# A change to a kernel

A Trainium2 kernel in Tile. Each change is traced through the code before it is run; then its result is given, and at the end why.

## The inputs

From the reference program:

~~~python
D_MODEL = 1024
BATCH = 1
SEQ = 1024
DEPTH = 1
HEAD_DIM = 64
ATTN_HEADS = 8
RWKV_HEADS = 8
ATTN_WIDTH = ATTN_HEADS * HEAD_DIM
RWKV_WIDTH = RWKV_HEADS * HEAD_DIM
MIX_WIDTH = ATTN_WIDTH + RWKV_WIDTH
DECAY_LORA = 64
ICLR_LORA = 64
GATE_LORA = 128
RWKV_COLS = 3 * RWKV_WIDTH + DECAY_LORA + ICLR_LORA + GATE_LORA
IN_COLS = 3 * ATTN_WIDTH + RWKV_COLS
DILATED_PATTERNS = ((128, 1), (512, 4), (2048, 16))
ATTN_BLOCK = 128
D_FF = -(-8 * D_MODEL // (3 * 256)) * 256
NORM_EPS = 1e-6
LNX_EPS = 64e-5
kernel_name = 'hymba_dilated_attn_rwkv7_swiglu'
_first_inputs = setup_inputs
_narrow_inputs = setup_inputs
~~~

The reference program's inputs, by name, type and shape:

~~~text
x: float32 [1, 1024, 1024]
norm1_g: float32 [1, 1024]
w_in: float32 [1, 1024, 3328]
q_norm_g: float32 [1, 64]
k_norm_g: float32 [1, 64]
attn_out_g: float32 [1, 512]
rwkv_mu: float32 [1, 1792]
w0: float32 [1, 512]
w2: float32 [1, 64, 512]
a0: float32 [1, 512]
a2: float32 [1, 64, 512]
g2: float32 [1, 128, 512]
k_k: float32 [1, 512]
k_a: float32 [1, 512]
r_k: float32 [1, 8, 64]
lnx_g: float32 [1, 512]
lnx_b: float32 [1, 512]
w_out: float32 [1, 1024, 1024]
norm2_g: float32 [1, 1024]
w_gate: float32 [1, 1024, 2816]
w_up: float32 [1, 1024, 2816]
w_down: float32 [1, 2816, 1024]
~~~

## The kernel

This version passes the check below. Parts that the changes do not touch are left out, as marked.

~~~python
import math
from contextlib import ExitStack
import concourse.bass as bass
import concourse.tile as tile
from concourse import mybir
from concourse._compat import with_exitstack
F32 = mybir.dt.float32
F32R = mybir.dt.float32r
AF = mybir.ActivationFunctionType
ALU = mybir.AluOpType
AX = mybir.AxisListType
PSUM = bass.MemoryType.PSUM
DRAM = bass.MemoryType.DRAM
S = 1024
D = 1024
KT = 8
DFF = 2816
NFF = DFF // 128
HB = 512
LC = 64
NC8 = HB // LC
GS = 2
NW = 5
NLAST = 3
KAPPA = -0.5 * math.exp(-0.5)
V_MU, V_W0, V_A0, V_KK, V_KA, V_RK, V_QG, V_KG, NV = 0, 14, 18, 22, 26, 30, 34, 35, 36
C_ID, C_MASK, C_IND, C_SCAN, C_UINIT, NCST = 0, 128, 256, 258, 770, 1026
NFIX = C_MASK
LAG = {"PE": 200, "ACT": 145, "DVE": 140, "POOL": 65, "SP": 900}
OWN = {"PE": 0, "ACT": 100, "DVE": 130, "POOL": 95, "SP": 900}
def bc(ap, shape):
    return ap.broadcast_to(shape)
class Op:
    def __init__(self, eng, name, fn, a, k):
        self.eng, self.name, self.fn, self.a, self.k = eng, name, fn, a, k
class Lane:
    def __init__(self, kind, eng):
        self.kind, self.eng = kind, eng
    def __getattr__(self, name):
        fn = getattr(self.eng, name)
        return lambda *a, **k: Op(self.kind, name, fn, a, k)
class Wait:
    def __init__(self, *marks):
        self.marks = marks
class Mark:
    def __init__(self, mark):
        self.mark = mark
class Get:
    def __init__(self, kind="bank", n=None):
        self.kind, self.n = kind, n
class Free:
    def __init__(self, tag, kind="bank"):
        self.tag, self.kind = tag, kind
class Stream:
    def __init__(self, gen, rank):
        self.gen, self.rank, self.head, self.t, self.done, self.gift = gen, rank, None, 0.0, False, None
class Flow:
    def __init__(self):
        self.now, self.clk, self.marks, self.streams = 0.0, {}, {}, []
        self.slots, self.keys, self.count, self.shared = {}, {}, {}, set()
        self.free = {}
    def tile(self, pool, shape, dtype, name, tag=None, bufs=1):
        tag = tag or name
        t = pool.tile(shape, dtype, name=name, tag=tag, bufs=bufs)
        n = self.count.get((id(pool), tag), 0)
        self.count[id(pool), tag] = n + 1
        self.keys[t.tensor.name] = id(pool), tag, n % bufs
        return t
    def add(self, rank, gen):
        s = Stream(gen, rank)
        s.t = self.now
        self.streams.append(s)
        self.streams.sort(key=lambda s: s.rank)
        return s
    def scan(self, op):
        def size(ap):
            n = 1
            for d in ap.shape[1:]:
                n *= d
            return n
        args = [("out" if i == 0 else "in", v) for i, v in enumerate(op.a)] + list(op.k.items())
        aps = [(k, v) for k, v in args if hasattr(v, "tensor")]
        op.wr = [self.keys[v.tensor.name] for k, v in aps if k in ("out", "accum_out") and v.tensor.name in self.keys]
        op.rd = [self.keys[v.tensor.name] for k, v in aps if k not in ("out", "accum_out") and v.tensor.name in self.keys]
        op.wr += [k for k in op.rd if k[0] in self.shared]
        n = max(size(v) for k, v in aps)
        ptr = sum(hasattr(op.k.get(k), "tensor") for k in ("scale", "bias", "scalar", "scalar1"))
        if op.eng == "PE":
            if op.name == "transpose":
                op.cost = 110
            else:
                n, m, k = size(op.k["out"]), size(op.k["lhsT"]), op.k["lhsT"].shape[0]
                passes = 1 if op.k["lhsT"].dtype != F32 else 2 if max(m, k) <= 64 else 4
                op.cost = 0.4167 * max(n, m) * passes + 3
        elif op.eng == "SP":
            op.bytes = 4 * max(size(v) * v.shape[0] for k, v in aps)
        elif op.eng == "POOL":
            op.cost = (280 if op.k.get("op") == ALU.pow else 100) + 93 * ptr + n * (168 if op.k.get("op") == ALU.pow else
                                            {"tensor_tensor": 2.15, "tensor_copy": 3.4}.get(op.name, 1.1))
        elif op.eng == "ACT":
            op.cost = 95 + 0.83 * n + 93 * ptr + 91 * ("accum_out" in op.k)
        else:
            op.cost = 65 + 1.04 * n + 64 * ptr
    def advance(self, s):
        while s.head is None and not s.done:
            gift, s.gift = s.gift, None
            try:
                s.head = s.gen.send(gift)
            except StopIteration:
                s.done = True
            if isinstance(s.head, Mark):
                self.marks[s.head.mark] = s.t
                s.head = None
            elif isinstance(s.head, Free):
                self.free[s.head.kind][s.head.tag] = s.t
                s.head = None
            elif isinstance(s.head, Op):
                self.scan(s.head)
    def ready(self, s):
        op = s.head
        if isinstance(op, Wait):
            if any(m not in self.marks for m in op.marks):
                return None
            return max(self.marks[m] for m in op.marks)
        if isinstance(op, Get):
            t, n = sorted(self.free[op.kind].values()), op.n or 1
            return t[n - 1] if len(t) >= n else None
        r = self.clk.get(op.eng, 0.0)
        if op.eng == "SP":
            r = max(r, self.clk.get("queues", 0.0) - 3000)
        for keys, which in ((op.rd, 0), (op.wr, 0), (op.wr, 1)):
            for k in keys:
                if k in self.slots:
                    for e, t in self.slots[k][which].items():
                        if e != op.eng or (e == "SP" and (keys is op.rd or which)):
                            r = max(r, t + LAG[e] + (60 if op.eng == "PE" else 0))
                        elif keys is op.rd and which == 0:
                            r = max(r, t + OWN[e])
        return r
    def issue(self, s, r):
        op = s.head
        s.head = None
        if isinstance(op, Wait):
            return
        if isinstance(op, Get):
            free = self.free[op.kind]
            s.gift = sorted(free, key=free.get)[:op.n or 1]
            for tag in s.gift:
                del free[tag]
            if op.n is None:
                s.gift = s.gift[0]
            return
        start = max(r, self.now)
        if op.eng == "SP":
            self.clk["SP"] = start + 475
            end = max(start + 1125, self.clk.get("queues", 0.0)) + op.bytes / 360
            self.clk["queues"] = end
        else:
            self.clk[op.eng] = end = start + op.cost
        for keys, which in ((op.rd, 1), (op.wr, 0)):
            for k in keys:
                self.slots.setdefault(k, ({}, {}))[which][op.eng] = end
        s.t = end + (LAG["SP"] if op.eng == "SP" else 0)
        self.emit(op)
    def emit(self, op):
        op.fn(*op.a, **op.k)
    def run(self, until):
        while True:
            best = None
            for s in self.streams:
                self.advance(s)
            for s in self.streams:
                if s.done:
                    continue
                r = self.ready(s)
                if r is None:
                    continue
                if best is None or r < best[0]:
                    best = r, s
                    if r <= self.now:
                        break
            self.streams = [s for s in self.streams if not s.done]
            if all(s.done for s in until):
                return
            assert best, [(s.gen.__name__, s.head.marks) for s in self.streams if isinstance(s.head, Wait)]
            self.now = max(self.now, best[0])
            self.issue(best[1], best[0])
@with_exitstack
def hymba_kernel(ctx: ExitStack, tc: tile.TileContext, x, w_in, w2a2, g2, w_out, w_gate, w_up,
                 w_down, vecs, norm1_g, norm2_g, attn_out_g, lnx_g, lnx_b, cst, tab, out):
    nc = tc.nc
    ctx.enter_context(tc.manual_schedule())
    flow = Flow()
    ACT, DVE, POOL = Lane("ACT", nc.scalar), Lane("DVE", nc.vector), Lane("POOL", nc.gpsimd)
    PE, SP = Lane("PE", nc.tensor), Lane("SP", nc.sync)
    T = flow.tile
    const = ctx.enter_context(tc.tile_pool(name="const", bufs=1))
    psum = ctx.enter_context(tc.tile_pool(name="psum", bufs=1, space=PSUM))
    dram = ctx.enter_context(tc.tile_pool(name="dram", bufs=1, space=DRAM))
    flow.shared.add(id(psum))
    flow.free["bank"] = {f"bank{i}": 0.0 for i in range(4)}
    def bank(tag):
        return T(psum, [128, 512], F32, tag, bufs=2 if tag == "chain" else 1)
    cs = const.tile([128, NFIX], F32, name="cs")
    vc = const.tile([128, NV], F32, name="vc")
    ident = cs[:, C_ID:C_ID + 128]
    idb = const.tile([64, 64], mybir.dt.bfloat16, name="idb")
    nhalf = const.tile([128, 16], F32, name="nhalf")
    omm = const.tile([128, 14], F32, name="omm")
    w0h = const.tile([128, 8], F32, name="w0h")
    kah = const.tile([128, 8], F32, name="kah")
    indr = const.tile([128, 8], F32, name="indr")
    def col(i):
        return vc[:, i:i + 1]
    qk_d = [[dram.tile([512, S], F32, name=f"{n}{p}_d") for p in "hl"] for n in "qk"]
    rkv_d = dram.tile([1536, S], F32, name="rkv_d")
    v_d = dram.tile([S, 512], F32, name="v_d")
    mix_d = dram.tile([S, 512], F32, name="mix_d")
    def pow_rsqrt(o, i):
        return POOL.tensor_tensor(out=o, in0=i, in1=nhalf[:, 0:o.shape[1]], op=ALU.pow)
    def split(src, hi, lo, eng=DVE):
        yield ACT.activation(hi, src, AF.Copy)
        yield eng.tensor_tensor(out=lo, in0=src, in1=hi.bitcast(F32), op=ALU.subtract)
    def passes(hi_a, lo_a, hi_b, lo_b):
        return ((hi_a, hi_b), (hi_a, lo_b), (lo_a, hi_b))
    def transposes(ps, src, n=4):
        for j in range(n):
            yield PE.transpose(out=ps[:, j * 128:(j + 1) * 128], in_=src[:, j * 128:(j + 1) * 128], identity=ident)
    def transpose_split(src, hi, lo):
        for g in range(2):
            tag = yield Get()
            ps = bank(tag)
            yield from transposes(ps, src[:, 512 * g:512 * g + 512])
            n = 4 // len(hi[g])
            for j, (h, l) in enumerate(zip(hi[g], lo[g])):
                yield from split(ps[:, 128 * n * j:128 * n * j + 128 * n].rearrange("p (k t) -> p k t", k=n), h, l)
            yield Free(tag)
    def mm3(out, a, b, asl, bsl, ks=range(KT)):
        n, last = 0, 3 * len(ks) - 1
        for x_, y_ in passes(*a, *b):
            for k in ks:
                yield PE.matmul(out=out, lhsT=x_[:, k, asl], rhs=y_[:, k, bsl], start=(n == 0), stop=(n == last))
                n += 1
    def norm_T(pool, xt, xn, gbc, hi, lo, e):
        ss = T(pool, [128, 1], F32, f"nss{e}")
        yield ACT.activation(xn, xt, AF.Square, accum_out=ss)
        rs = T(pool, [128, 1], F32, f"nrs{e}")
        yield POOL.tensor_scalar(out=ss, in0=ss, scalar1=1.0 / D, scalar2=1e-6, op0=ALU.mult, op1=ALU.add)
        yield pow_rsqrt(rs, ss)
        yield DVE.scalar_tensor_tensor(out=xn, in0=xt, scalar=rs[:, 0:1], in1=gbc, op0=ALU.mult, op1=ALU.mult)
        yield from transpose_split(xn, hi, lo)
    px = tc.tile_pool(name="px", bufs=1)
    PX = px.__enter__()
    p1 = tc.tile_pool(name="p1", bufs=1)
    P1 = p1.__enter__()
    def inputs(h, q, n):
        if h:
            return [T(P1, [128, 4, HB], F32R, f"xn1{q}{n}")]
        if q == 0:
            return [T(PX, [128, 4, HB], F32R, f"xn0{n}", tag="x0", bufs=2)]
        return [T(PX, [128, 2, HB], F32R, f"xn1{n}{j}", tag="x1", bufs=4) for j in range(2)]
    xin = [[[inputs(h, q, n) for n in "hl"] for q in range(2)] for h in range(2)]
    tc.swap_default_side()
    pr = tc.tile_pool(name="pr", bufs=1)
    PR = pr.__enter__()
    tc.swap_default_side()
    pw = tc.tile_pool(name="pw", bufs=1)
    PW = pw.__enter__()
    rc = PR.tile([128, NCST - NFIX], F32, name="rc")
    smask = rc[:, 0:128]
    ind = rc[:, C_IND - NFIX:C_IND - NFIX + 2]
    w2a2s = PR.tile([128, 512], F32, name="w2a2s")
    g2s = PR.tile([128, 512], F32, name="g2s")
    wa = [T(PR, [128, HB], F32, f"wa{h}") for h in range(2)]
    gl = [T(PR, [128, HB], F32, f"gl{h}") for h in range(2)]
    Ssets = [[T(PR, [128, 128], F32, f"S{i}{p}") for p in range(2)] for i in range(2)]
    xts = {}
    def intake():
        gbc = T(PR, [128, D], F32, "gbc", tag="N")
        xts["g"] = gbc
        for i in range(8):
            tag, bufs = ([("M", 3)] * 3 + [("VS", 2)] * 2 + [("ra", 3)] * 3)[i]
            xts[i] = T(PR, [128, D], F32, "xt", tag=tag, bufs=bufs)
        for i in range(8):
            yield SP.dma_start(xts[i], x[i * 128:(i + 1) * 128, :])
            if i == 0:
                yield SP.dma_start(cs, cst[:, 0:NFIX])
                yield SP.dma_start(gbc, bc(norm1_g, [128, D]))
            yield Mark(("xin", i))
        yield SP.dma_start(vc, vecs)
        yield Mark("vecs")
        yield SP.dma_start(rc, cst[:, NFIX:NCST])
        yield SP.dma_start(w2a2s, w2a2)
        yield SP.dma_start(g2s, g2)
        yield Mark("constants")
    def prepare():
        yield POOL.memset(nhalf, -0.5)
        yield Wait("vecs")
        yield DVE.tensor_scalar(out=omm, in0=vc[:, V_MU:V_MU + 14], scalar1=-1.0, scalar2=1.0, op0=ALU.mult, op1=ALU.add)
        yield DVE.tensor_scalar(out=w0h, in0=vc[:, V_W0:V_W0 + 8], scalar1=0.5, scalar2=None, op0=ALU.mult)
        yield DVE.tensor_scalar(out=kah[:, 0:4], in0=vc[:, V_KA:V_KA + 4], scalar1=0.5, scalar2=None, op0=ALU.mult)
        yield DVE.tensor_scalar(out=kah[:, 4:8], in0=vc[:, V_KA:V_KA + 4], scalar1=-0.5, scalar2=1.0, op0=ALU.mult, op1=ALU.add)
        yield DVE.tensor_copy(idb, cs[0:64, C_ID:C_ID + 64])
        for p in Ssets:
            for s in p:
                yield POOL.memset(s, 0.0)
        yield Wait("constants")
        for b in range(4):
            yield DVE.tensor_scalar(out=indr[:, 2 * b:2 * b + 2], in0=ind, scalar1=col(V_RK + b), scalar2=None, op0=ALU.mult)
        yield Mark("prepared")
    def norms(e):
        for i in range(e, 8, 2):
            h, o = i // 4, 128 * (i % 4)
            xn = T(PR, [128, D], F32, "xn", tag=("kb", "kbT")[e], bufs=1 + e)
            yield Wait(("xin", i))
            yield from norm_T(PR, xts[i], xn, xts["g"], *[[[t[:, :, o:o + 128] for t in xin[h][q][n]] for q in range(2)] for n in range(2)], e)
            yield Mark(("x", i))
    w_in_v = w_in.rearrange("(k p) c -> p k c", p=128)
    blocks = ["wa", "gl"]
    for b in range(4):
        blocks += [("rkv", 4 + b), ("rkv", b), ("rkv", 8 + b)]
    for g in range(4):
        blocks += [("qk", 0, g), ("qk", 1, g), ("v", g)]
    def column(blk):
        if blk == "wa":
            return 1536 + 12 * 128
        if blk == "gl":
            return 1536 + 13 * 128
        if blk[0] == "rkv":
            return 1536 + blk[1] * 128
        if blk[0] == "qk":
            return 512 * blk[1] + 128 * blk[2]
        return 1024 + 128 * blk[1]
    weights, products = {}, {}
    turns = [(u, (0, 1)) for u in range(len(blocks) - NLAST)] + [(u, (h,)) for h in range(2) for u in range(len(blocks) - NLAST, len(blocks))]
    def load_in():
        for n, (u, hs) in enumerate(turns):
            c0 = column(blocks[u])
            for q in range(2):
                raw = T(PW, [128, 4, 128], F32, "inraw", bufs=2)
                yield SP.dma_start(raw, w_in_v[:, 4 * q:4 * q + 4, c0:c0 + 128])
                if 2 * n + q >= 3:
                    yield Wait(("inused", 2 * n + q - 3))
                hi = T(PW, [128, 4, 128], F32R, "inhi", bufs=3)
                lo = T(PW, [128, 4, 128], F32R, "inlo", bufs=3)
                yield from split(raw, hi, lo, POOL)
                weights["in", n, q] = hi, lo
                yield Mark(("inw", n, q))
    def load_weights(pool, srcs, name, rbufs=1, sbufs=2, eng=DVE):
        for u, src in enumerate(srcs):
            raw = T(pool, [128, KT, 128], F32, name + "raw", bufs=rbufs)
            yield SP.dma_start(raw, src)
            if u >= sbufs:
                yield Wait((name, u - sbufs, 1))
            hi = T(pool, [128, KT, 128], F32R, name + "hi", bufs=sbufs)
            lo = T(pool, [128, KT, 128], F32R, name + "lo", bufs=sbufs)
            yield from split(raw, hi, lo, eng)
            weights[name, u] = hi, lo
            yield Mark((name + "w", u))
    def inproj():
        users, m = {}, 0
        for n, (u, hs) in enumerate(turns):
            for q in range(2):
                yield Wait(("inw", n, q))
                for h in hs:
                    if q == 0:
                        mm = m % 2
                        yield Wait(*([("taken",) + users[mm]] if mm in users else []), *([("x", i) for i in range(4 * h, 4 * h + 4)] if u == 0 else []))
                        products[u, h] = bank(f"mm{mm}")
                        users[mm] = u, h
                        m += 1
                    i = 0
                    for a, b in passes(*weights["in", n, q], *xin[h][q]):
                        for k in range(4):
                            yield PE.matmul(out=products[u, h], lhsT=a[:, k, :], rhs=b[k * len(b) // 4][:, k % (4 // len(b)), :], start=(q == 0 and i == 0), stop=(q == 1 and i == 11))
                            i += 1
                    if q:
                        yield Mark(("in", u, h))
                yield Mark(("inused", 2 * n + q))
    lasts = {}
    def feed(h):
        for u, blk in enumerate(blocks):
            yield Wait(("in", u, h))
            ps = products[u, h]
            yield Wait("prepared", "constants")
            if blk in ("wa", "gl") or blk[0] == "rkv":
                c = 12 if blk == "wa" else 13 if blk == "gl" else blk[1]
                t = {"wa": wa, "gl": gl}[blk][h] if blk in ("wa", "gl") else T(PW, [128, HB], F32, f"stage{h}", bufs=2)
                yield ACT.activation(t, ps, AF.Copy, scale=omm[:, c:c + 1])
                yield DVE.scalar_tensor_tensor(out=t[:, 1:], in0=ps[:, 0:HB - 1], scalar=col(V_MU + c), in1=t[:, 1:],
                                               op0=ALU.mult, op1=ALU.add)
                if h == 0:
                    lasts[c] = T(PW, [128, 1], F32, "last", bufs=2)
                    yield DVE.tensor_scalar(out=lasts[c], in0=ps[:, HB - 1:HB], scalar1=col(V_MU + c), scalar2=None, op0=ALU.mult)
                    yield Mark(("last", c))
                yield Mark(("taken", u, h))
                if h == 1:
                    yield Wait(("last", c))
                    yield DVE.tensor_tensor(out=t[:, 0:1], in0=t[:, 0:1], in1=lasts[c], op=ALU.add)
                if blk == "wa":
                    yield ACT.activation(t[0:64, :], t[0:64, :], AF.Tanh)
                    yield Mark(("wa", h))
                elif blk == "gl":
                    yield ACT.activation(t, t, AF.Tanh, scale=0.5)
                    yield POOL.tensor_scalar(out=t, in0=t, scalar1=0.5, scalar2=0.5, op0=ALU.mult, op1=ALU.add)
                    yield Mark(("gl", h))
                else:
                    yield SP.dma_start(rkv_d[c * 128:(c + 1) * 128, h * HB:(h + 1) * HB], t)
                    yield Mark(("rkv", c, h))
            elif blk[0] == "qk":
                _, which, g = blk
                hs = slice(h * HB, (h + 1) * HB)
                sq = T(PW, [128, HB], F32, f"sqf{h}", tag=f"tmpf{h}")
                yield ACT.activation(sq, ps, AF.Square)
                qs = T(PW, [128, HB], F32, f"qs{h}", tag=f"stage{h}", bufs=2)
                yield ACT.activation(qs, ps, AF.Copy, scale=col((V_QG, V_KG)[which]))
                yield Mark(("taken", u, h))
                sm = T(PR, [128, 8], F32, f"smf{h}")
                yield from square_sums(sm, sq)
                yield DVE.tensor_scalar(out=sm, in0=sm, scalar1=1.0 / 64, scalar2=1e-6, op0=ALU.mult, op1=ALU.add)
                rs = T(PR, [128, 8], F32, f"rsf{h}")
                yield pow_rsqrt(rs, sm)
                if which == 0:
                    yield POOL.tensor_scalar(out=rs, in0=rs, scalar1=0.125, scalar2=None, op0=ALU.mult)
                ex = T(PW, [128, 8, 64], F32, f"exf{h}", tag=f"tmpf{h}")
                yield from head_spread(rs, ex)
                tag = yield Get()
                rb = bank(tag)
                yield from transposes(rb, ex.rearrange("p a b -> p (a b)"))
                yield DVE.tensor_tensor(out=qs, in0=qs, in1=rb, op=ALU.mult)
                yield Free(tag)
                qh = T(PW, [128, HB], F32R, f"qh{h}", tag=f"tmpf{h}")
                yield ACT.activation(qh, qs, AF.Copy)
                yield POOL.tensor_tensor(out=qs.bitcast(F32R), in0=qs, in1=qh.bitcast(F32), op=ALU.subtract)
                yield SP.dma_start(qk_d[which][0][128 * g:128 * g + 128, hs], qh.bitcast(F32))
                yield SP.dma_start(qk_d[which][1][128 * g:128 * g + 128, hs], qs)
                yield Mark(("qk", which, g, h))
            else:
                g = blk[1]
                vf = T(PW, [128, HB], F32, f"vf{h}", tag=f"stage{h}", bufs=2)
                yield ACT.activation(vf, ps, AF.Copy)
                yield Mark(("taken", u, h))
                tag = yield Get()
                pt = bank(tag)
                yield from transposes(pt, vf)
                vo = T(PW, [128, 4, 128], F32, f"vo{h}", tag=f"stage{h}", bufs=2)
                yield ACT.activation(vo, pt.rearrange("p (j d) -> p j d", j=4), AF.Copy)
                yield Free(tag)
                yield SP.dma_start(v_d[h * HB:(h + 1) * HB, 128 * g:128 * g + 128].rearrange("(j p) c -> p j c", p=128), vo)
                yield Mark(("v", g, h))
    def head_sums(ps, sq, ind=ind):
        for j in range(4):
            yield PE.matmul(out=ps[:, 2 * j:2 * j + 2], lhsT=sq[:, j * 128:(j + 1) * 128], rhs=ind, start=True, stop=True)
    def square_sums(sm, sq):
        tag = yield Get()
        ps = bank(tag)
        yield from transposes(ps, sq)
        yield DVE.tensor_reduce(out=sm, in_=ps.rearrange("p (a d) -> p a d", d=64), axis=AX.X, op=ALU.add)
        yield Free(tag)
    def head_spread(rs, ex):
        yield ACT.activation(ex, bc(rs.rearrange("p (a b) -> p a b", b=1), [128, 8, 64]), AF.Copy)
    uinit = rc[:, C_UINIT - NFIX:C_UINIT - NFIX + 256].rearrange("p (i t) -> p i t", i=8)
    units = {}
    ulist = [(0, 0), (1, 0), (0, 1), (2, 0), (1, 1), (3, 0), (2, 1), (3, 1)]
    def rt(name, shape, bufs=1, tag=None):
        return T(PR, shape, F32, name, tag=tag, bufs=bufs)
    def decays():
        for n in range(8):
            b, hf = ulist[n]
            if n == 0:
                yield Wait(("x", 7), ("x", 6), "prepared", "constants")
            else:
                yield Wait(("kb", n - 1))
            cu = rt("cu", [128, HB])
            ta = rt("ta", [128, HB])
            yield Wait(("wa", hf))
            tag = yield Get()
            zw = bank(tag)
            yield PE.matmul(out=zw, lhsT=w2a2s[0:64, b * 128:(b + 1) * 128], rhs=wa[hf][0:64, :], start=True, stop=True)
            yield ACT.activation(cu, zw, AF.Tanh, scale=0.5, bias=w0h[:, b:b + 1])
            yield POOL.tensor_scalar(out=cu, in0=cu, scalar1=KAPPA, scalar2=KAPPA, op0=ALU.mult, op1=ALU.add)
            za = bank(tag)
            yield PE.matmul(out=za, lhsT=w2a2s[64:128, b * 128:(b + 1) * 128], rhs=wa[hf][64:128, :], start=True, stop=True)
            yield ACT.activation(ta, za, AF.Tanh, scale=0.5, bias=w0h[:, 4 + b:5 + b])
            yield Free(tag)
            units[n] = u = {"ta": ta}
            yield Mark(("ta", n))
            sc = rc[:, C_SCAN - NFIX:C_SCAN - NFIX + HB]
            ccv = cu.rearrange("p (c l) -> p c l", c=NC8)
            yield DVE.tensor_tensor_scan(out=cu, data0=sc, data1=cu, initial=0.0, op0=ALU.mult, op1=ALU.add)
            u["E"] = E = rt("E", [128, NC8, LC + 1])
            yield ACT.activation(E[:, :, 1:LC + 1], ccv, AF.Exp)
            yield POOL.memset(E[:, :, 0:1], 1.0)
            u["Ei"] = Ei = rt("Ei", [128, HB])
            yield ACT.activation(Ei, cu, AF.Exp, scale=-1.0)
            yield Mark(("E", n))
    def keys():
        for n in range(8):
            b, hf = ulist[n]
            if n:
                yield Wait(("kb", n - 1), ("bonus", n - 1))
            else:
                yield Wait(("x", 7), ("x", 6), "prepared", "constants")
            rx, kx = [rt(nm, [128, HB]) for nm in ("rx", "kx")]
            for i, t in ((1, kx), (0, rx)):
                yield Wait(("rkv", 4 * i + b, hf))
                yield SP.dma_start(t, rkv_d[(4 * i + b) * 128:(4 * i + b + 1) * 128, hf * HB:(hf + 1) * HB])
            sq = rt("sq", [128, HB], tag="tmpprep")
            yield ACT.activation(sq, kx, AF.Square, scale=col(V_KK + b))
            sm = rt("sm", [128, 8])
            yield from square_sums(sm, sq)
            yield DVE.tensor_scalar(out=sm, in0=sm, scalar1=1e-24, scalar2=None, op0=ALU.max)
            rs = rt("rs", [128, 8])
            yield pow_rsqrt(rs, sm)
            yield Wait(("ta", n))
            u = units[n]
            ta = u["ta"]
            m = rt("m", [128, HB], tag="tmpprep")
            yield POOL.tensor_scalar(out=m, in0=ta, scalar1=kah[:, b:b + 1], scalar2=kah[:, 4 + b:5 + b], op0=ALU.mult, op1=ALU.add)
            k2 = rt("k2", [128, HB])
            yield DVE.tensor_tensor(out=k2, in0=kx, in1=m, op=ALU.mult)
            ex = rt("ex", [128, 8, 64], tag="tmpprep")
            yield from head_spread(rs, ex)
            tag = yield Get()
            rb = bank(tag)
            yield from transposes(rb, ex.rearrange("p a b -> p (a b)"))
            kkn = rt("kkn", [128, HB])
            yield DVE.scalar_tensor_tensor(out=kkn, in0=kx, scalar=col(V_KK + b), in1=rb, op0=ALU.mult, op1=ALU.mult)
            yield Free(tag)
            u.update(rx=rx, k2=k2, kkn=kkn)
            yield Mark(("keys", n))
    def scoring():
        for n in range(8):
            b, hf = ulist[n]
            yield Wait(("E", n), ("keys", n))
            u = units[n]
            E, Ei, rx, k2, kkn, ta = (u[k] for k in ("E", "Ei", "rx", "k2", "kkn", "ta"))
            Eiv = Ei.rearrange("p (c l) -> p c l", c=NC8)
            kknv = kkn.rearrange("p (c l) -> p c l", c=NC8)
            if n >= 3:
                yield Wait(("chain", n - 3))
            if n:
                yield Wait(("kbT", n - 1))
            ec = rt("ec", [128, NC8], bufs=3)
            ra = rt("ra", [128, NC8, 128], bufs=3)
            kb = rt("kb", [128, NC8, 128])
            yield DVE.tensor_tensor(out=ra[:, :, LC:], in0=kknv, in1=E[:, :, 0:LC], op=ALU.mult)
            yield DVE.scalar_tensor_tensor(out=kkn, in0=ta, scalar=1.0, in1=kkn, op0=ALU.add, op1=ALU.mult)
            yield DVE.tensor_tensor(out=ra[:, :, 0:LC], in0=rx.rearrange("p (c l) -> p c l", c=NC8), in1=E[:, :, 1:], op=ALU.mult)
            yield POOL.tensor_copy(ec, E[:, :, LC:LC + 1].rearrange("p c a -> p (c a)"))
            yield DVE.scalar_tensor_tensor(out=kb[:, :, LC:], in0=kknv, scalar=-0.5, in1=Eiv, op0=ALU.mult, op1=ALU.mult)
            yield DVE.tensor_tensor(out=kb[:, :, 0:LC], in0=k2.rearrange("p (c l) -> p c l", c=NC8), in1=Eiv, op=ALU.mult)
            u.update(ra=ra, ec=ec, kb=kb)
            yield Mark(("kb", n))
            yield POOL.tensor_tensor(out=k2, in0=rx, in1=k2, op=ALU.mult)
            u["M"] = M = rt("M", [128, 2, NC8, 128], bufs=3)
            mk = bc(smask.rearrange("p (a t) -> p a t", a=1), [128, 4, 128])
            for g in range(2):
                for e in range(2):
                    tag = yield Get()
                    ps = bank(tag)
                    for i in range(4):
                        c = 4 * g + i
                        yield PE.matmul(out=ps[:, i * 128:(i + 1) * 128], lhsT=kb[64 * e:64 * e + 64, c, :],
                                        rhs=ra[64 * e:64 * e + 64, c, :], start=True, stop=True)
                    Me = M[:, e, 4 * g:4 * g + 4, :]
                    psv = ps.rearrange("p (i t) -> p i t", i=4)
                    if e:
                        yield ACT.activation(Me, psv, AF.Copy)
                        yield Free(tag)
                        yield POOL.tensor_tensor(out=Me, in0=Me, in1=mk, op=ALU.mult)
                    else:
                        yield DVE.tensor_tensor(out=Me, in0=psv, in1=mk, op=ALU.mult)
                        yield Free(tag)
            yield Mark(("M", n))
            if n >= 4:
                yield Wait(("post", n - 4))
            tag = yield Get()
            bs = bank(tag)
            yield from head_sums(bs, k2, indr[:, 2 * b:2 * b + 2])
            yield Mark(("bonus", n))
            u["bon"] = bon = rt("bon", [128, 8], bufs=4)
            yield DVE.tensor_copy(bon, bs[:, 0:8])
            yield Free(tag)
            yield Mark(("bon", n))
    def sides():
        for n in range(8):
            b, hf = ulist[n]
            if n >= 2:
                yield Wait(("post", n - 2))
            yield Wait(("rkv", 8 + b, hf), ("E", n))
            vx = rt("vx", [128, HB], tag="gt")
            yield SP.dma_start(vx, rkv_d[(8 + b) * 128:(9 + b) * 128, hf * HB:(hf + 1) * HB])
# ... lines 594 to 601 left out
            VS = rt("VS", [128, 4, 2, 128], bufs=2)
# ... lines 603 to 622 left out
    def invert():
        for n in range(8):
# ... lines 625 to 634 left out
            N = Nf[:, 0:1024].rearrange("p (s t) -> p s t", s=32)
            yield POOL.memset(Nf[:, 0:1024:33], 1.0)
            U = rt("U", [128, 8, 32], bufs=2)
# ... lines 638 to 645 left out
    def merge():
        for n in range(8):
            yield Wait(("U", n))
            U, M = units[n]["U"], units[n]["M"]
# ... lines 650 to 670 left out
    def chain():
        for n in range(8):
# ... lines 673 to 680 left out
            def vside(c):
                vs = VS[:, c // 2, c % 2, :]
                X = bank("chain")
                yield PE.matmul(out=X[0:64, 510:512], lhsT=idb, rhs=idb[:, 0:2], start=True, stop=False, skip_group_check=True)
                for e in range(2):
                    yield PE.matmul(out=X[64:128, 64 * e:64 * e + 64], lhsT=M[0:64, e, c, 64:128], rhs=vs[0:64, 64 * e:64 * e + 64],
                                    start=(e == 0), stop=False, skip_group_check=True)
                return X, vs
            nxt = yield from vside(0)
            for c in range(NC8):
# ... lines 691 to 697 left out
                R = rt("R", [128, 128], bufs=2)
# ... lines 699 to 708 left out
                if gc < 15:
                    for e in range(2):
                        o = slice(64 * e, 64 * e + 64)
                        if gc > 0:
                            yield DVE.scalar_tensor_tensor(out=Sn[o, o], in0=X[o, 256 + 64 * e:320 + 64 * e], scalar=ec[o, c:c + 1],
                                                           in1=Sp[o, o], op0=ALU.mult, op1=ALU.add)
                        else:
                            yield DVE.tensor_scalar(out=Sn[o, o], in0=X[o, 256 + 64 * e:320 + 64 * e], scalar1=ec[o, c:c + 1],
                                                    scalar2=None, op0=ALU.mult)
# ... lines 718 to 724 left out
    def post():
        def b8(t):
            return bc(t.rearrange("p (a b) -> p a b", b=1), [128, 8, 64])
        for n in range(8):
            b, hf = ulist[n]
            yield Wait(("sides", n), ("bon", n))
            u = units[n]
            yield Wait(("gl", hf), *([("vt", n + 1)] if n < 7 else []))
            u["gt"] = gt = rt("gt", [128, 4, 128], bufs=1)
            tag = yield Get()
# ... lines 735 to 771 left out
    def attn_load():
        for n, (hf, h) in enumerate(visits):
# ... lines 774 to 777 left out
            L = HB * (hf + 1)
            if n == 0:
                yield Wait(("in", len(blocks) - 1, 0))
            kk = T(PX, [128, 2 * S], F32R, "kk", tag="x0", bufs=2)
            Q2 = T(PX, [128, HB], F32R, "q2", tag="x1", bufs=4)
            bias = T(PX, [128, S], F32, "bias", tag="x1", bufs=4)
            KH, KL = kk[:, 0:S], kk[:, S:2 * S]
# ... lines 785 to 816 left out
    pacc = ctx.enter_context(tc.tile_pool(name="pacc", bufs=1, reuse_waits="tile"))
    po_ = tc.tile_pool(name="po", bufs=1, reuse_waits="tile")
    PO = po_.__enter__()
    tc.swap_default_side()
    pa = tc.tile_pool(name="pa", bufs=1, reuse_waits="tile")
    PA = pa.__enter__()
# ... lines 823 to 828 left out
        tiles = range(4 * hf, 4 * hf + 4)
        order += [(h, i) for h in range(6) for i in tiles] + [(h, i) for i in tiles for h in (6, 7)]
    def attend(w):
        while order:
# ... lines 833 to 838 left out
            L = 128 * (i + 1)
            parts = [(n0, min(L, n0 + 512)) for n0 in range(0, L, 512)]
            sb = sbs[w].pop() if sbs[w] else T(PA, [128, S], F32, f"sb{w}")
            mx = T(PA, [128, 2], F32, f"mx{w}")
            work = []
# ... lines 844 to 849 left out
            for q, (n0, n1, tag, ps) in enumerate(work):
                yield DVE.tensor_tensor_reduce(out=sb[:, n0:n1], in0=ps[:, 0:n1 - n0], in1=bias[:, S - L + n0:S - L + n1],
                                               op0=ALU.add, op1=ALU.max, scale=1.0, scalar=-3e38, accum_out=mx[:, q:q + 1])
                yield Free(tag)
            if L > 512:
                yield DVE.tensor_scalar(out=mx[:, 0:1], in0=mx[:, 0:1], scalar1=mx[:, 1:2], scalar2=-1.0, op0=ALU.max, op1=ALU.mult)
            else:
                yield DVE.tensor_scalar(out=mx[:, 0:1], in0=mx[:, 0:1], scalar1=-1.0, scalar2=None, op0=ALU.mult)
            yield ACT.activation(sb[:, 0:L], sb[:, 0:L], AF.Exp, bias=mx[:, 0:1], accum_out=den[:, i, e:e + 1])
# ... lines 859 to 874 left out
    def finish():
# ... lines 876 to 878 left out
        for g, i0, i1 in parts:
# ... lines 880 to 890 left out
            yield pow_rsqrt(ro, sf)
            eng = POOL if g < 3 else DVE
            yield eng.tensor_tensor(out=Of, in0=Of, in1=bc(ro.rearrange("p (a b) -> p a b", b=1), [128, 2 * ni, 64]), op=ALU.mult)
            yield eng.tensor_tensor(out=Oc, in0=Oc, in1=bc(agb[:, 128 * g:128 * g + 128].rearrange("p (a t) -> p a t", a=1), [128, ni, 128]), op=ALU.mult)
# ... lines 895 to 906 left out
    def load_wo():
        for n, k in enumerate((4, 5, 6, 7, 0, 1, 2, 3)):
            if n == 4:
                yield Wait(("mixed", 0, 3))
            wo[k] = [T(PA if n < 4 else PO, [128, D], F32R, f"wo{l}{k}") for l in "hl"]
            for h in range(2):
                hs = slice(h * HB, (h + 1) * HB)
                raw = T(PO, [128, HB], F32, "woraw", bufs=2)
                yield SP.dma_start(raw, w_out[k * 128:(k + 1) * 128, hs])
                yield from split(raw, wo[k][0][:, hs], wo[k][1][:, hs])
            yield Mark(("wo", k))
    def residual():
        for i in range(8):
            yield Wait(("mixed", 0, i), ("wo", 7))
            yield SP.dma_start(acc[i], x[i * 128:(i + 1) * 128, :])
            yield Mark(("residual", i))
        yield SP.dma_start(g2bc, bc(norm2_g, [128, D]))
        yield Mark("g2")
    def mix_load():
        for i in range(8):
            yield Wait(*rounds[0][1][i], *([("mixed", 0, i - 2)] if i >= 2 else []))
            mixes[i] = T(PA, [128, 512], F32, f"mixr{i}")
            yield SP.dma_start(mixes[i], mix_d[i * 128:(i + 1) * 128, :])
            yield Mark(("mix", 0, i))
    def mix_T():
        for n, (r, i) in enumerate(steps):
            nk = len(rounds[r][0])
            if n >= 2:
                yield Wait(("outp",) + steps[n - 2])
            yield Wait(*([("mix", 0, i)] if r == 0 else rounds[1][1][i]))
            mh = T(PO, [128, 4, 128], F32R, "mh", bufs=2)
            ml = T(PO, [128, 4, 128], F32R, "ml", bufs=2)
            tag = yield Get()
            ps = bank(tag)
            if r == 0:
                yield from transposes(ps, mixes[i], nk)
            else:
                for g in range(nk):
                    yield PE.transpose(out=ps[:, 128 * g:128 * g + 128], in_=pairs[g][0][:, i].rearrange("p e d -> p (e d)"), identity=ident)
# ... lines 946 to 949 left out
    def outproj():
        for n, (r, i) in enumerate(steps):
# ... lines 952 to 954 left out
            for hf in range(2):
# ... lines 956 to 960 left out
                for a, w in ((mh, 0), (mh, 1), (ml, 0)):
                    for j, k in enumerate(ks):
                        yield PE.matmul(out=ps, lhsT=a[:, j, :], rhs=wo[k][w][:, hs], start=(m == 0), stop=(m == 3 * len(ks) - 1))
                        m += 1
                yield Mark(("osum", r, i, hf))
            yield Mark(("outp", r, i))
    def add_up():
        for r, i in steps:
            yield Wait(("residual", i))
            for hf in range(2):
                hs = slice(hf * HB, (hf + 1) * HB)
                yield Wait(("osum", r, i, hf))
                yield DVE.tensor_tensor(out=acc[i][:, hs], in0=sums[r, i, hf], in1=acc[i][:, hs], op=ALU.add)
                yield Mark(("added", r, i, hf))
    def norms2(e, ne, half, pool):
        for i in range(4 * half + e, 4 * half + 4, ne):
            o = 128 * (i % 4)
            yield Wait("g2", ("added", 1, i, 0), ("added", 1, i, 1))
            xn = T(pool, [128, D], F32, f"nxn{e}")
            yield from norm_T(pool, acc[i], xn, g2bc, *[[[t[half][:, 4 * q:4 * q + 4, o:o + 128]] for q in range(2)] for t in (xnh, xnl)], e)
            yield Mark(("x2", i))
    def first_round():
        yield Wait(("outp", 0, 7))
# ... lines 984 to 989 left out
    pf = ctx.enter_context(tc.tile_pool(name="pf", bufs=1, reuse_waits="tile"))
# ... lines 991 to 1000 left out
    PG = ctx.enter_context(tc.tile_pool(name="pg", bufs=1, reuse_waits="tile"))
# ... lines 1002 to 1004 left out
    def ffproj():
        for u in range(2 * NFF):
            yield Wait(("ffw", u))
            for h in range(2):
                yield Wait(*([("fftaken", u - 1, h)] if u else [("x2", i) for i in range(4 * h, 4 * h + 4)]))
                tag = yield Get()
                ps = bank(tag)
                yield from mm3(ps, weights["ff", u], (xnh[h], xnl[h]), slice(0, 128), slice(0, HB))
                products["ff", u, h] = ps, tag
                yield Mark(("ff", u, h))
# ... lines 1015 to 1035 left out
    def load_down():
        for f in range(NFF):
            raw = T(PG, [128, D], F32, "wdraw")
            yield SP.dma_start(raw, w_down[f * 128:(f + 1) * 128, :])
            if f >= 2 * GS - 1:
                yield Wait(("down", (f - 2 * GS + 1) // GS))
            dh = T(PG, [128, D], F32R, "dh", bufs=2 * GS - 1)
            dl = T(PG, [128, D], F32R, "dl", bufs=2 * GS - 1)
            yield from split(raw, dh, dl)
            downs[f] = dh, dl
            yield Mark(("d", f))
# ... lines 1047 to 1068 left out
    def accumulate():
        m = 0
        for g in range(NFF // GS):
            for i in range(8):
                for hf in range(2):
                    cs_ = slice(hf * HB, (hf + 1) * HB)
                    yield Wait(("dsum", m))
                    yield DVE.tensor_tensor(out=acc[i][:, cs_], in0=products["down", m], in1=acc[i][:, cs_], op=ALU.add)
                    yield Mark(("added", m))
                    m += 1
                if g == NFF // GS - 1:
                    yield SP.dma_start(out[i * 128:(i + 1) * 128, :], acc[i])
    flow.run([flow.add(21, load_down()), flow.add(22, hidden()),
              flow.add(23, accumulate()), flow.add(24, down()), flow.add(25, ffproj())])
_INS = ["x", "w_in", "w2a2", "g2", "w_out", "w_gate", "w_up", "w_down", "vecs", "norm1_g", "norm2_g",
# ... lines 1084 to 1100 left out
def _layout(inputs):
# ... lines 1102 to 1107 left out
    cols += [np.tile(a[n].reshape(64), 2)[:, None] for n in ("q_norm_g", "k_norm_g")]
# ... lines 1109 to 1113 left out
def kernel(**inputs):
    import concourse.bacc as _bacc
    from concourse.bass_utils import run_bass_kernel_spmd as _run
    w = _layout(inputs)
    nc = _bacc.Bacc("TRN2", target_bir_lowering=False, num_devices=1)
    arrays = {f"in_{n}_dram": w[n] for n in _INS}
    args = [nc.dram_tensor(f"in_{n}_dram", w[n].shape, mybir.dt.from_np(w[n].dtype), kind="ExternalInput").ap() for n in _INS]
    args.append(nc.dram_tensor("out_0_dram", (S, D), F32, kind="ExternalOutput").ap())
    with tile.TileContext(nc) as tc:
        hymba_kernel(tc, *args)
    r = _run(nc, [arrays], core_ids=[0])
    return r.results[0]["out_0_dram"].reshape(1, S, D)
~~~

## The check

Each version is built for the chip and then run in the instruction-level simulator with its race detector on. The run must end, and the outputs must be finite and agree with the reference within bounds. A version can fail by a data race, a semaphore race, a deadlock, NaN or inf, wrong values, a read of memory that it has not written, or a refusal by the build. The simulator fills memory that was never written with NaN and refuses most reads of bytes that still belong to an earlier tile. Tile gives a tile its slot at its first write; tiles of one tag take their slots in the order in which the code first writes them, while other ready work may be reordered; a deadlock over slots is found when the kernel is built.

## Change 1, to the kernel above

~~~diff
--- before.py
+++ after.py
@@ -21,6 +21,7 @@
 NC8 = HB // LC
 GS = 2
 NW = 5
+NFIRST = 3
 NLAST = 3
 KAPPA = -0.5 * math.exp(-0.5)
 V_MU, V_W0, V_A0, V_KK, V_KA, V_RK, V_QG, V_KG, NV = 0, 14, 18, 22, 26, 30, 34, 35, 36
@@ -332,7 +333,8 @@
             return 512 * blk[1] + 128 * blk[2]
         return 1024 + 128 * blk[1]
     weights, products = {}, {}
-    turns = [(u, (0, 1)) for u in range(len(blocks) - NLAST)] + [(u, (h,)) for h in range(2) for u in range(len(blocks) - NLAST, len(blocks))]
+    turns = [(u, (h,)) for h in range(2) for u in range(NFIRST)] + [(u, (0, 1)) for u in range(NFIRST, len(blocks) - NLAST)]
+    turns += [(u, (h,)) for h in range(2) for u in range(len(blocks) - NLAST, len(blocks))]
     def load_in():
         for n, (u, hs) in enumerate(turns):
             c0 = column(blocks[u])
@@ -365,7 +367,7 @@
                 for h in hs:
                     if q == 0:
                         mm = m % 2
-                        yield Wait(*([("taken",) + users[mm]] if mm in users else []), *([("x", i) for i in range(4 * h, 4 * h + 4)] if u == 0 else []))
+                        yield Wait(*([("taken",) + users[mm]] if mm in users else []), *([("x", i) for i in range(4 * h, 4 * h + 4)] if u < max(1, NFIRST) else []))
                         products[u, h] = bank(f"mm{mm}")
                         users[mm] = u, h
                         m += 1
@@ -390,7 +392,7 @@
                 yield DVE.scalar_tensor_tensor(out=t[:, 1:], in0=ps[:, 0:HB - 1], scalar=col(V_MU + c), in1=t[:, 1:],
                                                op0=ALU.mult, op1=ALU.add)
                 if h == 0:
-                    lasts[c] = T(PW, [128, 1], F32, "last", bufs=2)
+                    lasts[c] = T(PW, [128, 1], F32, "last", bufs=4)
                     yield DVE.tensor_scalar(out=lasts[c], in0=ps[:, HB - 1:HB], scalar1=col(V_MU + c), scalar2=None, op0=ALU.mult)
                     yield Mark(("last", c))
                 yield Mark(("taken", u, h))
~~~

### Trace

1. The hunks, in order.
 - `NFIRST = 3` is a new constant.
 - `turns` changes: blocks 0, 1, 2 are visited for h=0, then again for h=1. Blocks 3 to 22 keep `(0, 1)`, and 23 to 25 stay split. This touches `weights["in", n, q]`, tags `inhi`/`inlo`/`inraw`, PSUM tags `mm0`/`mm1` and `inused` indices.
 - `inproj` waits on `("x", i)` for `u < 3` instead of `u == 0`.
 - Tag `last` in PW goes from 2 to 4 slots.

2. Turn list. `blocks` has 2 + 12 + 12 = 26 entries: wa, gl, rkv4, rkv0, rkv8, and so on. The turns are n=0..2: (0,0),(1,0),(2,0); n=3..5: (0,1),(1,1),(2,1); n=6..25: blocks 3..22 in pairs; n=26..31: the tail. Each (u,h) appears exactly once: 3·2 + 20·2 + 3·2 = 52. `load_in` and `inproj` enumerate the same list, so `weights["in", n, q]` matches in both. A repeated block is reloaded under its own n through `column(blocks[u])`.

3. Weight slots. Load index 2n+q waits for `("inused", 2 * n + q - 3)`, with three slots. At index 6 (n=3, q=0) slot 0 was used by index 3, whose `inused` mark is emitted after its matmuls. The middle and last (index 63 waits on 60) follow the same count. `inraw` index j reuses j-2, whose split was emitted earlier in the same stream.

4. PSUM slots. m=0 (0,0) mm0; m=1 (1,0) mm1; m=2 (2,0) mm0 after taken(0,0); m=3 (0,1) mm1 after taken(1,0); m=4 (1,1) mm0 after taken(2,0); m=5 (2,1) mm1 after taken(0,1); m=6 (3,0) mm0 after taken(1,1); m=7 (3,1) mm1 after taken(2,1). Could a pair turn share one bank across both halves? `mm = m % 2` and m rises by one at each visit, so each pair gets mm0 and mm1. The group flags are `start=(q == 0 and i == 0)` on 12+12 matmuls; each group owns its bank, so the zero-region clearing in the Trainium skill's "PSUM — Partial Sum Buffer" cannot hit the other's sum.

5. Does a `taken` wait form a cycle? taken(0,0) comes from `feed(0)` after `in(0,0)`, prepared and constants; none of those depends on `inproj`. taken(1,0) needs only feed(0) to pass u=1, and taken(0,1) needs in(0,1), emitted before m=5 asks. Each `feed(h)` walks u upward, and for each h the turns do too. For h=0 the order is 0,1,2,3..22,23,24,25; h=1 is the same.

6. Input readiness. The first h=1 visit is now n=3 and waits on x4..x7 since u=0; the first h=0 visit waits on x0..x3. The norm streams need `xin` loads, `gbc` and banks from `Get`, not the mm banks. Their progress does not need any feed result. The waits at u=1 and u=2 are already met.

7. `last` slots are the tight place. `feed(0)` writes lasts for c=12, 13, 4 before `feed(1)` reads any. Two slots would leave the third write waiting on a read of lasts[12] whose product lies further on. With four: c=12 slot 0, 13 slot 1, 4 slot 2, 0 (u=3) slot 3. The fifth is u=4, c=8, slot 0: is lasts[12] already read? in(4,0) is emitted after (3,1) obtained mm1, hence after taken(2,1). `feed(1)` reached that only after its u=0 and u=1 additions of lasts. So slot 0 is free.
 u=5 wants slot 1: in(5,0) follows (4,1), hence taken(3,1), so u=0..2 are read. Last, u=13 takes u=9's slot; taken(11,1) precedes, so u=10 and below are read.

8. Who writes the value read at h=1? `lasts[c]` is keyed by c, and `Wait(("last", c))` precedes the read. For u=2, h=1, lasts[4] sits in slot 2, next claimed at u=6, after taken(4,1). Value and slot both hold.

9. Are the boundary columns right? `t[:, 0:1]` at h=1 adds mu times column 511 of half 0 for the same c; the second visit recomputes with the same weights, so the arithmetic is unchanged. `wa[h]`, `gl[h]` and the `rkv_d` column ranges differ per h.

10. Later reuse. `attn_load` waits for `("in", 25, 0)` before taking `x0`/`x1` slots. All h=0 visits, including the moved ones, come earlier. `decays`, `keys` and `sides` wait for named marks (`wa`, `rkv`), all still produced, and `decays` waits for `wa` before `Get`, so it holds no bank meanwhile. The bodies of turn, sides, invert, merge, chain, post are partly or wholly left out; nothing printed there depends on the n of `turns`.

11. Space: two more [128,1] slots are tens of bytes per partition; the total cannot be formed from the printed lines. No operand's type or engine changes.

12. Weighing: no fault found. The riskiest new access is the fifth `last` write over lasts[12], closed by `bufs=4` together with `("taken",) + users[mm]` at (3,1). What remains is the unseen lines and the altered emission order. The forecast is a pass.

Verdict before the run: it passes the check (chance of passing: 89 in 100).

### Result

The version passed the check.

## Why change 1 passed

A near version deadlocked:

~~~text
DeadlockException: Deadlock detected!
Tile last_490 (needed by I-495, InstTensorScalarPtr from kernel.py::167) is waiting for a slot of tag 'last' (without tag= or offset=, a tile's tag is its name) of pool 'pw' (bufs=2); all of that tag's slots are held by last_391, last_432.
Tile mm0_519 (needed by I-520, InstMatmult from kernel.py::167) is waiting for a slot of tag 'mm0' (without tag= or offset=, a tile's tag is its name) of pool 'psum' (bufs=1); all of that tag's slots are held by mm0_419.
[cut]
~~~

From that version to this one:

~~~diff
--- before.py
+++ after.py
@@ -393,5 +393,5 @@
                                                op0=ALU.mult, op1=ALU.add)
                 if h == 0:
-                    lasts[c] = T(PW, [128, 1], F32, "last", bufs=2)
+                    lasts[c] = T(PW, [128, 1], F32, "last", bufs=4)
                     yield DVE.tensor_scalar(out=lasts[c], in0=ps[:, HB - 1:HB], scalar1=col(V_MU + c), scalar2=None, op0=ALU.mult)
                     yield Mark(("last", c))
~~~

The place most likely to break is tag `last`. The new `turns` list visits blocks 0, 1 and 2 for h=0 before any h=1 visit, so `feed(0)` can write three boundary columns (c=12, 13, 4) before `feed(1)` reads the first.

The near version had `bufs=2`. Its message shows last_490 waiting while last_391 and last_432 hold both slots. These are likely the third, first and second of those columns. The write I-495 also reads the product of (2,0), likely mm0_419. So mm0_519, likely the bank for (1,1), waits too. The read of lasts[12] that would free a slot likely stands behind I-495 on the Vector queue, in the order in which the code emitted the two, if `manual_schedule` keeps that order as its name suggests.

With `bufs=4`, the first rewrite is the fifth column, u=4. `in(4,0)` is emitted only after (3,1) took mm1, which waits for `taken(2,1)`. By then `feed(1)` has emitted its additions for u=0 and u=1, so slot 0 has its reader ahead of the write. The same distance holds up to u=13, which takes u=9's slot after `taken(11,1)`. The rule is from the code and the message: where an engine's queue keeps the order in which the code emitted its instructions, a slot's last reader on that queue must be issued before a write on it that needs that slot.

The trace in hindsight. The forecast was right, and step 7 decided it: its prediction for two slots matches the message. Its "before `feed(1)` reads any" is not forced by the printed waits, since of the `taken` marks in(0,1) needs `taken(0,0)` and `taken(1,0)` but not `taken(2,0)`; the near run likely shows that order.

Step 5 is false in "none of those depends on `inproj`": `in(0,0)` is marked by `inproj` itself. No cycle follows, because (0,0) is the first visit and waits for no `taken` mark.

The other counts hold: 26 blocks, 32 turns, 64 loads, 52 visits, 12+12 matmuls per group, u=13 over u=9. Steps 10 and 12 leave doubts about left-out lines and emission order; the pass settles them for the simulator's check only. A chip run is not run.

To carry over. When a reordered loop lets one stream run several blocks ahead of the stream that reads its small carried tiles, count the tiles written before the first read. Then check for each reused slot that its reader is emitted before the next write.
